# A change to a kernel

A Trainium2 kernel in raw Bass. Each change is traced through the code before it is run; then its result is given, and at the end why.

## The inputs

From the reference program:

~~~python
D_MODEL = 2048
BATCH = 1
SEQ = 256
DEPTH = 1
DEC_BATCH = 8
DEC_SEQ = 1
PAST_LEN = 2048
PAGE_SIZE = 128
N_META = 16
GLA_HEADS = 4
GLA_DK = 128
GLA_DV = 256
GLA_RANK = 16
GLA_TAU = 16.0
GLA_CHUNK = 64
SWA_HEADS = 16
SWA_KV_HEADS = 4
SWA_GROUP = SWA_HEADS // SWA_KV_HEADS
SWA_HD = 64
WINDOW = 128
D_FF = 5632
EPS = 1e-6
GLA_QK = GLA_HEADS * GLA_DK
GLA_V = GLA_HEADS * GLA_DV
SWA_Q = SWA_HEADS * SWA_HD
SWA_KV = SWA_KV_HEADS * SWA_HD
SPLITS = (GLA_QK, GLA_QK, GLA_V, GLA_V, GLA_RANK, SWA_Q, SWA_KV, SWA_KV, D_MODEL, D_MODEL)
IN_PROJ = 2 * GLA_QK + 2 * GLA_V + GLA_RANK + SWA_Q + 2 * SWA_KV + 2 * D_MODEL
kernel_name = "hybrid_gla_swa_macaron_meta_step"
F32 = jnp.float32
_drawn_inputs = setup_inputs
def setup_inputs(seed: int = 0) -> dict:
    key = jax.random.key(seed)
    ks = jax.random.split(key, 32)
    WB = min(WINDOW, PAST_LEN)
    def nrm(k, shape, scale):
        return jax.random.normal(k, shape, F32) * scale
    def gain(k, shape):
        return 1.0 + 0.02 * jax.random.normal(k, shape, F32)
    return {
        "x_prompt": nrm(ks[0], (BATCH, SEQ, D_MODEL), 1.0),
        "x_sample": nrm(ks[1], (DEC_BATCH, DEC_SEQ, D_MODEL), 1.0),
        "cache_meta_k": nrm(ks[2], (DEPTH, DEC_BATCH, N_META, SWA_KV_HEADS, SWA_HD), 1.0),
        "cache_meta_v": nrm(ks[3], (DEPTH, DEC_BATCH, N_META, SWA_KV_HEADS, SWA_HD), 1.0),
        "cache_win_k": nrm(ks[4], (DEPTH, DEC_BATCH, WB, SWA_KV_HEADS, SWA_HD), 1.0),
        "cache_win_v": nrm(ks[5], (DEPTH, DEC_BATCH, WB, SWA_KV_HEADS, SWA_HD), 1.0),
        "state_gla": nrm(ks[6], (DEPTH, DEC_BATCH, GLA_HEADS, GLA_DK, GLA_DV), 1.0),
        "meta_tokens": nrm(ks[7], (N_META, D_MODEL), 1.0),
        "ffn1_norm": gain(ks[8], (DEPTH, D_MODEL)),
        "ffn1_w_in": nrm(ks[9], (DEPTH, D_MODEL, 2 * D_FF), D_MODEL ** -0.5),
        "ffn1_w_out": nrm(ks[10], (DEPTH, D_FF, D_MODEL), D_FF ** -0.5),
        "mix_norm": gain(ks[11], (DEPTH, D_MODEL)),
        "w_in": nrm(ks[12], (DEPTH, D_MODEL, IN_PROJ), D_MODEL ** -0.5),
        "gla_a_up": nrm(ks[13], (DEPTH, GLA_RANK, GLA_QK), GLA_RANK ** -0.5),
        "gla_a_bias": nrm(ks[14], (DEPTH, GLA_QK), 0.1),
        "gla_out_norm": gain(ks[15], (DEPTH, GLA_V)),
        "w_gla_o": nrm(ks[16], (DEPTH, GLA_V, D_MODEL), GLA_V ** -0.5),
        "swa_sinks": nrm(ks[17], (DEPTH, SWA_HEADS), 0.5),
        "w_swa_o": nrm(ks[18], (DEPTH, SWA_Q, D_MODEL), SWA_Q ** -0.5),
        "gate_bias": nrm(ks[19], (DEPTH, 2 * D_MODEL), 0.1),
        "w_out": nrm(ks[20], (DEPTH, D_MODEL, D_MODEL), D_MODEL ** -0.5),
        "ffn2_norm": gain(ks[21], (DEPTH, D_MODEL)),
        "ffn2_w_in": nrm(ks[22], (DEPTH, D_MODEL, 2 * D_FF), D_MODEL ** -0.5),
        "ffn2_w_out": nrm(ks[23], (DEPTH, D_FF, D_MODEL), D_FF ** -0.5),
        "final_norm": gain(ks[24], (D_MODEL,)),
    }
def setup_inputs(seed=0):
    import zlib
    import numpy as np
    out = dict(_drawn_inputs(seed))
    spreads = {}
    factors = {'ffn1_norm': 4.987,
     'gla_out_norm': 59.653,
     'swa_sinks': 64.0,
     'gate_bias': 4.288,
     'ffn2_norm': 21.479,
     'final_norm': 22.479,
     'cache_meta_k': 5.456,
     'cache_meta_v': 4.177,
     'w_swa_o': 3.311}
    for name, (base, spread) in spreads.items():
        noise = np.random.default_rng([zlib.crc32(name.encode()), seed]).standard_normal(out[name].shape)
        drawn = base * np.exp(spread * noise) if base else spread * noise
        out[name] = __import__('jax').numpy.asarray(drawn.astype(out[name].dtype))
    for name, factor in factors.items():
        out[name] = (out[name] * factor).astype(out[name].dtype)
    return out
~~~

## The kernel

This version passes the check below. Parts that the changes do not touch are left out, as marked.

~~~python
from contextlib import ExitStack
import numpy as np
import concourse.bass as bass
from concourse import mybir
ALU = mybir.AluOpType
ACT = mybir.ActivationFunctionType
AX = mybir.AxisListType
F32 = mybir.dt.float32
F32R = mybir.dt.float32r
P = 128
D = 2048
DFF = 5632
KD = D // P
FT = DFF // P
CH = 4
FC = FT // CH
NP_, NS, NM = 256, 8, 16
TR = NP_ + NS
TA = TR + NM
M0 = TR
GH, DK, DV, RANK = 4, 128, 256, 16
# ... lines 22 to 27 left out
GA_COLS = (KD - 1) * RANK + P
# ... lines 29 to 37 left out
W_OUT = MERGE2 + 4
FFN2 = W_OUT + KD // 2
N_PAIRS = FFN2 + FFN_PAIRS
GQ, GK, GV, SQ, SK, SV, KDUP = 0, 4, 8, 16, 24, 26, 28
def build_layer(nc, t):
    ctx = ExitStack()
    with ctx:
        def sb(name, shape, dt=F32):
            return ctx.enter_context(nc.sbuf_tensor(name, shape, dt))
        def sem(name):
            return ctx.enter_context(nc.semaphore(name))
        x_hi = sb("x_hi", [P, KD, TA], F32R)
        x_lo = sb("x_lo", [P, KD, TA], F32R)
# ... lines 51 to 58 left out
        hT = sb("hT", [P, KD, TA])
        proj = sb("proj", [P, 32, TA])
        rstd = sb("rstd", [P, TA])
# ... lines 62 to 64 left out
        s1_hi = y_hi[:, 0:FC * TA].rearrange("p (k t) -> p k t", k=FC)
        s1_lo = y_lo[:, 0:FC * TA].rearrange("p (k t) -> p k t", k=FC)
# ... lines 67 to 69 left out
        gains = sb("gains", [P, 4, KD])
# ... lines 71 to 84 left out
        def at(o, *shape, parts=P):
            n = int(np.prod(shape))
            v = R[0:parts, o:o + n]
            if len(shape) == 2:
                v = v.rearrange("p (a b) -> p a b", a=shape[0])
            if len(shape) == 3:
                v = v.rearrange("p (a b c) -> p a b c", a=shape[0], b=shape[1])
            return v
# ... lines 93 to 99 stand in the diff
        v_meta = at(2240, 256, parts=NM)
        dist0, dist1 = at(2500, 144), at(2644, 272)
        bias_s = at(336, 144)
        sc = at(3060, 2, 4, 272)
        pT = at(5236, 3, 512)
        v_tok = at(1408, 2, 256)
        kT_win = at(3232, NS, 2, WIN + 1)
        kT_meta = at(1024, 2, NS, NM)
        q_pad = at(1280, NS, NH)
        ssc = at(1408, 144)
        sT, sT_meta = at(1552, P), at(1680, P, parts=NM)
        k_new = at(320, 2, NS)
        pTs, pTs_meta = at(1808, P), at(1936, P, parts=NM)
        v_win = proj[:, SK:SK + NS, 0:256]
        v_meta_s = at(3232, NS, 256, parts=NM)
        oT = at(0, 8, TR)
        spl, mnz = at(5300, GH, TA), at(2112, GH, TA)
        bc = mnz
        scan_keep = at(512, TA)
        S = at(3232, GH, DV)
        Pd = at(4256, CK, GH, CK)
        k_tok = at(5280, 512, parts=CP)
        gv_tok = at(5792, 1024, parts=CP)
# ... lines 123 to 126 left out
        mid, edl = hT[:, 0:8, M0:TA], hT[:, 8:16, M0:TA]
        qd, attT = proj[:, 16:24, M0:TA], proj[0:CP, 24:32, M0:TA]
        S0 = R[:, 3136:3136 + 3 * GH * DV].rearrange("p (n h v) -> p n h v", n=3, h=GH)
        osq = [proj[:, 0:4, 0:TR], at(5184, 4, TR)]
        ostd, ors = at(2112, GH, TR), at(3168, GH, TR)
        ow, rsum = at(5184, 4, TR), proj[:, 0:4, 0:TR]
        gb_n, sigb, m1, m2 = (at(5184 + TR * i, TR) for i in range(4))
        r_act, r_sg = a_up[:, 0:TR], gadT[:, 0:TR]
        siga = proj[:, 16:32, 0:TR]
        merged = proj[:, 0:16, 0:TR]
        bank = [ctx.enter_context(nc.psum_tensor(f"bank{i}", [P, 512], F32)) for i in range(8)]
        raw_loaded = [sem("raw_loaded0"), sem("raw_loaded1")]
        hi_split, lo_split = sem("hi_split"), sem("lo_split")
        slab_done, bank_free = sem("slab_done"), sem("bank_free")
        gains_loaded = sem("gains_loaded")
        x_loaded = [sem(f"x_loaded{i}") for i in range(4)]
        consts_loaded, tables_loaded = sem("consts_loaded"), sem("tables_loaded")
        eps_set, acc_zero, sq_done, acc_done = sem("eps_set"), sem("acc_zero"), sem("sq_done"), sem("acc_done")
        sq2_done, acc2_done = sem("sq2_done"), sem("acc2_done")
        xhi_done, xlo_done = sem("xhi_done"), sem("xlo_done")
        sumsq_done, std_done, rstd_done = sem("sumsq_done"), sem("std_done"), sem("rstd_done")
        sig_done, acta_done, s_done, shi_done, slo_done = (
            sem(n) for n in ("sig_done", "acta_done", "s_done", "shi_done", "slo_done"))
        gahi_done, galo_done, gad_done, gadT_done = (
            sem(n) for n in ("gahi_done", "galo_done", "gad_done", "gadT_done"))
        kv_out, kdup_done, vtr_done, vtok_done = (sem(n) for n in ("kv_out", "kdup_done", "vtr_done", "vtok_done"))
        scores_done, sc_done, soft_step, exp_done = (
            sem(n) for n in ("scores_done", "sc_done", "soft_step", "exp_done"))
        p_ready, ptr_done, pT_done, so_done, sohi_done, solo_done = (
            sem(n) for n in ("p_ready", "ptr_done", "pT_done", "so_done", "sohi_done", "solo_done"))
        kwin_loaded, vwin_loaded, vmeta_loaded, knew_done, qpad_done = (
            sem(n) for n in ("kwin_loaded", "vwin_loaded", "vmeta_loaded", "knew_done", "qpad_done"))
        swa_pe, swa_act, swa_dve, win_out = (sem(n) for n in ("swa_pe", "swa_act", "swa_dve", "win_out"))
        scan_loaded, bias_loaded = sem("scan_loaded"), sem("bias_loaded")
        z_done, prep_act, prep_dve = sem("z_done"), sem("prep_act"), sem("prep_dve")
        (g_eb, g_dl, g_edl, g_kd, g_diff, g_exp, g_pk, g_P, g_att, g_attT, g_kt, g_vt, g_ktok, g_vtok,
         g_vbuf, g_qd, g_o, g_oT, g_kv, g_S) = (sem(n) for n in (
            "g_eb", "g_dl", "g_edl", "g_kd", "g_diff", "g_exp", "g_pk", "g_P", "g_att", "g_attT", "g_kt",
            "g_vt", "g_ktok", "g_vtok", "g_vbuf", "g_qd", "g_o", "g_oT", "g_kv", "g_S"))
        state_out, nv_tr, nv_zero, nv_hi, nv_lo = (
            sem(n) for n in ("state_out", "nv_tr", "nv_zero", "nv_hi", "nv_lo"))
        s0_loaded = [sem(f"s0_loaded{i}") for i in range(3)]
        s0_stored = [sem(f"s0_stored{i}") for i in range(3)]
        rhi_done, rlo_done, r_sum = sem("rhi_done"), sem("rlo_done"), sem("r_sum")
        n_pick, n_vbc, n_decay, n_state, n_o, n_oT = (
            sem(n) for n in ("n_pick", "n_vbc", "n_decay", "n_state", "n_o", "n_oT"))
        r_sig, siga_done = sem("r_sig"), sem("siga_done")
        r_done = sem("r_done")
        g_mid, g_emid, g_kq = sem("g_mid"), sem("g_emid"), sem("g_kq")
        on_sq, on_sum, on_std, on_rs, on_w, on_g, ohi_done, olo_done = (
# ... lines 177 to 183 stand in the diff
            return d, s
        def columns(v, width, start=0):
            return slice(v * width + start, (v + 1) * width) if isinstance(v, int) else bass.ds(v * width + start, width - start)
        def pair_cols(u):
# ... lines 188 to 208 left out
        def to_tokens(act, u):
# ... lines 210 to 215 left out
            act.activation(gv_tok[0:n, 0:512], bank[4][0:n, :], ACT.Copy).then_inc(g_vtok, 1)
            act.activation(gv_tok[0:n, 512:], bank[5][0:n, :], ACT.Copy).then_inc(g_vtok, 1)
            act.wait_ge(g_kt, u + 1)
            act.activation(k_tok[0:n, :], bank[3][0:n, :], ACT.Copy).then_inc(g_ktok, 1)
        def out_tile(act, u):
            act.wait_ge(g_o, u)
            act.activation(oT[:, :, pair_cols(u)], bank[2][:, P:P + 8 * CP].rearrange("p (a b) -> p a b", a=8),
                           ACT.Copy).then_inc(g_oT, 1)
        def decay_to_end(dve, u):
            if later(u, 0):
                dve.wait_ge(g_kd, u)
                end = bc[:, :, columns(u - 1, CP, CP - 1)].unsqueeze(1).broadcast_to([P, 2, GH, CK])
                dve.tensor_tensor(halves(edl), end, by_half(bc[:, :, pair_cols(u)]), ALU.subtract).then_inc(g_dl, 1)
            else:
                dve.tensor_tensor(edl[:, 0:GH], bc[:, :, TA - 1:TA].broadcast_to([P, GH, CK]), bc[:, :, M0:TA],
                                  ALU.subtract).then_inc(g_dl, 1)
# ... lines 232 to 240 left out
        def mid_diffs(dve, u):
# ... lines 242 to 245 left out
            dve.tensor_tensor(mid[:, 0:GH], to, bc[:, :, columns(c, CK)], ALU.subtract).then_inc(g_mid, 1)
            dve.tensor_tensor(mid[:, GH:], bc[:, :, columns(c + 1, CK)], to, ALU.subtract).then_inc(g_mid, 1)
# ... lines 248 to 256 left out
        def token_diffs(dve, c):
# ... lines 258 to 260 left out
            dve.tensor_tensor(Pd, by_t(b), by_s(b), ALU.subtract).then_inc(g_diff, 1)
# ... lines 262 to 341 left out
        N_CONST = 12
        @block.sync
        def _(sp):
            def load_slab(src, half, b, kt, first=False):
                if not first:
                    sp.wait_ge(lo_split, 2 * half + b - 1)
                sp.dma_start(raw[:, b, 0:kt * P], src).then_inc(raw_loaded[b], 16)
            def load_pairs(w, half0, pairs, kt, i0=0):
                with sp.Fori(i0, pairs) as i:
                    for b in range(2):
                        load_slab(w[bass.ds(i, 1), b], half0 + i, b, kt)
            def load_tokens(q):
                sp.dma_start(hT[:, 4 * q:4 * q + 4, :], t["xT"][:, 4 * q:4 * q + 4, :]).then_inc(x_loaded[q], 16)
            sp.dma_start(gains[:], t["gains"]).then_inc(gains_loaded, 16)
            load_tokens(0)
            load_slab(t["w1_in"][0:1, 0], 0, 0, KD, first=True)
            for q in range(1, 4):
                load_tokens(q)
            load_slab(t["w1_in"][0:1, 1], 0, 1, KD, first=True)
            for dst, name in ((ones, "c_ones"), (ident, "c_ident"), (band, "c_band"), (gbias, "gbias"),
# ... lines 362 to 364 left out
                sp.dma_start(dst[:] if name != "a_up" else dst, t[name]).then_inc(consts_loaded, 16)
            sp.dma_start(sinks[:], t["sinks"].partition_broadcast(P)).then_inc(consts_loaded, 16)
            sp.dma_start(ga_raw, t["w_ga"]).then_inc(tables_loaded, 16)
            def ffn(w_in, w_out, half0, first=False):
                for c in range(CH):
                    h = half0 + c * (FC + KD // 2)
                    load_pairs(w_in[c * FC:(c + 1) * FC], h, FC, KD, i0=1 if first and c == 0 else 0)
                    load_pairs(w_out[c], h + FC, KD // 2, FC)
            ffn(t["w1_in"], t["w1_out"], 0, first=True)
            sp.dma_start(dist0, t["c_dist0"]).then_inc(tables_loaded, 16)
            sp.dma_start(dist1, t["c_dist1"]).then_inc(tables_loaded, 16)
            load_pairs(t["w_proj"][0:6], SWA_IN, 6, KD)
            load_pairs(t["w_proj"][6:14], GLA_IN, 8, KD)
            load_pairs(t["w_proj"][14:22], GATE_A, 8, KD)
            load_pairs(t["w_proj"][22:26], GLA_R, 4, KD)
            load_pairs(t["w_merge"], GATE_B, KD, KD)
# ... lines 381 to 387 stand in the diff
            sp.wait_ge(win_out, 32)
            sp.wait_ge(state_out, 16)
            for b in range(3):
                sp.wait_ge(s0_stored[b], 16 * len(range(b, NS, 3)))
        @block.gpsimd
        def _(pool):
# ... lines 394 to 404 left out
            for m in range(0, KD, 2):
# ... lines 406 to 408 left out
                add_square(hT[:, m, :], m // 2 + 1, TA, tiles=2)
            def residual_squares(r, half0, T):
                pool.wait_ge(bank_free, 2 * half0)
                zero_acc(r)
                with pool.Fori(0, KD) as m:
                    pool.wait_ge(bank_free, 2 * half0 + m + 1)
                    pool.wait_ge(acc_done, KD * r + m)
                    add_square(hT[:, bass.ds(m, 1), 0:T], KD * r - KD // 2 + m + 1, T)
# ... lines 417 to 453 left out
            with pool.Fori(1, NCP) as u:
# ... lines 455 to 470 left out
            for j in range(8):
# ... lines 472 to 474 left out
                                   ALU.add).then_inc(r_sum, 1)
                pool.wait_ge(r_sum, j + 1)
                pool.wait_ge(on_w, j + 1)
# ... lines 478 to 483 stand in the diff
                act.wait_ge(raw_loaded[b], 16 * (half + 1))
                if not first:
                    act.wait_ge(slab_done, 2 * half + b - 1)
                act.activation(w_hi[:, b, 0:kt * P], raw[:, b, 0:kt * P], ACT.Copy).then_inc(hi_split, 1)
            def tile_hi(r, m, x, T):
                act.activation(x[:, m, 0:T], hT[:, m, 0:T], ACT.Copy,
                               scale=gains[:, r, m]).then_inc(xhi_done, 1)
            def root(r, T):
                act.activation(warm[:], eps[:, 0:1], ACT.Sqrt)
# ... lines 493 to 504 stand in the diff
                            split_hi(half + 1, 1, kt_next)
                        act.wait_ge(s_done, f + 1)
# ... lines 507 to 513 stand in the diff
                    last = c == CH - 1
                    def outer(i, kt_next, split=True):
                        for b in range(2):
                            tile_first = isinstance(i, int)
                            if split and not tile_first:
                                split_hi(h1 + i + 1, b, kt_next)
                            if last and x_next is not None:
                                act.wait_ge(bank_free, 2 * (h1 + i) + b + 1)
                                tile_hi(r_next, bass.ds(2 * i + b, 1), x_next, T)
                            if split and tile_first:
                                split_hi(h1 + i + 1, b, kt_next)
                    with act.Fori(0, KD // 2 - 1) as i:
                        outer(i, FC)
                    outer(KD // 2 - 1, kt_after, split=h1 + KD // 2 < N_PAIRS)
            act.wait_ge(gains_loaded, 16)
            for m in range(KD):
                act.wait_ge(x_loaded[m // 4], 16)
                tile_hi(0, slice(m, m + 1), x_hi, TA)
                if m == 3:
# ... lines 533 to 543 stand in the diff
                    split_hi(SWA_IN + i + 1, b, KD)
            act.wait_ge(bank_free, 2 * GLA_IN)
            for a in range(2):
                for b in range(2):
                    act.activation(proj[64 * b:64 * b + 64, KDUP + a:KDUP + 4:2, :],
                                   proj[64 * a:64 * a + 64, SK:SK + 2, :], ACT.Copy).then_inc(kdup_done, 1)
# ... lines 550 to 556 left out
            def move_pT(u):
# ... lines 558 to 560 left out
                act.activation(pT_meta, bank[5][0:NM, :], ACT.Copy).then_inc(pT_done, 1)
                act.activation(pT[:, 0], bank[6][:], ACT.Copy).then_inc(pT_done, 1)
                src = bank[7] if u % 2 else bank[6]
                act.activation(pT[:, 1 if u % 2 else 2], src[:], ACT.Copy).then_inc(pT_done, 1)
            def out_hi(u):
                g, q0 = u // 2, (u % 2) * WIN
                act.wait_ge(so_done, u + 1)
                for jp in range(2):
                    src = bank[6][0:HD, :].rearrange("p (j e q) -> p e j q", j=2, e=2)[:, jp]
                    act.activation(y3_hi[64 * jp:64 * jp + 64, 8 + 2 * g:10 + 2 * g, q0:q0 + WIN], src,
                                   ACT.Copy).then_inc(sohi_done, 1)
            for u in range(8):
                half = GLA_IN + u
                split_hi(half + 1, 0, KD)
                if u == 0:
                    act.wait_ge(vtr_done, 1)
                    act.activation(v_tok, bank[2][:].rearrange("p (a b) -> p a b", a=2), ACT.Copy).then_inc(vtok_done, 1)
                    act.activation(v_meta, bank[3][0:NM, 0:256], ACT.Copy).then_inc(vtok_done, 1)
                    act.activation(v_new, bank[4][0:NS, 0:256], ACT.Copy).then_inc(vtok_done, 1)
# ... lines 580 to 585 left out
            act.activation(k_new, proj[:, SK:SK + 2, NP_:TR], ACT.Copy).then_inc(knew_done, 1)
            act.wait_ge(qpad_done, 1)
            for gp in range(2):
                for jp in range(2):
# ... lines 590 to 593 left out
                    act.activation(dst, src, ACT.Copy).then_inc(qpad_done, 1)
            def gate_a(half, m):
                act.activation(siga[:, m], siga[:, m], ACT.Sigmoid, bias=gbias[:, 0, m]).then_inc(siga_done, 1)
            for e in range(8):
# ... lines 598 to 615 left out
                if e == 2:
                    act.wait_ge(kwin_loaded, 32)
                    act.wait_ge(knew_done, 1)
                    act.activation(kT_win[:, :, :, WIN].rearrange("p b g -> p g b"), k_new, ACT.Copy).then_inc(knew_done, 1)
                if e == 3:
                    act.wait_ge(swa_pe, 1)
                    act.activation(sT, bank[2][:, 0:P], ACT.Copy).then_inc(swa_act, 1)
                    act.activation(sT_meta, bank[3][0:NM, 0:P], ACT.Copy).then_inc(swa_act, 1)
# ... lines 624 to 631 left out
                if e == 6:
                    act.wait_ge(swa_pe, 3)
                    act.activation(pTs, bank[3][:, 0:P], ACT.Copy).then_inc(swa_act, 1)
                    act.activation(pTs_meta, bank[3][0:NM, P:2 * P], ACT.Copy).then_inc(swa_act, 1)
                    key_decay(act, 1)
            act.wait_ge(swa_pe, 4)
            for gp in range(2):
                for jp in range(2):
                    dst, src = decode_out(gp, jp, y3_hi)
                    act.activation(dst, src, ACT.Copy).then_inc(swa_act, 1)
# ... lines 642 to 661 left out
            def gate_r_slab(half, b, c):
# ... lines 663 to 666 left out
                act.activation(y3_hi[:, slice(m, m + 1) if isinstance(m, int) else bass.ds(m, 1)], r_act,
                               ACT.Copy).then_inc(rhi_done, 1)
            pair_of_slabs(GATE_A + 4, 0, gate_a_slab)
            with act.Fori(1, 4) as v:
                pair_of_slabs(GATE_A + 4 + v, v, gate_a_slab)
            with act.Fori(4, NCP - 1) as v:
                pair_of_slabs(GATE_A + 4 + v, v, gate_r_slab)
            pair_of_slabs(GLA_R + 3, NCP - 1, gate_r_slab, more=False)
            def gate_b(m):
                act.activation(merged[:, m], merged[:, m], ACT.Sigmoid, bias=gbias[:, 1, m:m + 1]).then_inc(sigb_done, 1)
            def pick_token(u):
                if u >= 2:
                    act.wait_ge(n_vbc, u - 1)
                act.activation(pick[:, u % 2], ones[0:32 + NS, :], ACT.Copy,
                               scale=pick_scale[0:32 + NS, u:u + 1]).then_inc(n_pick, 1)
            act.activation(v_split.rearrange("p (a b) -> p a b", a=8),
                           ones[0:32 + NS, :].unsqueeze(1).broadcast_to([32 + NS, 8, P]), ACT.Copy,
                           scale=0.0).then_inc(nv_zero, 1)
            act.wait_ge(nv_tr, 1)
            act.wait_ge(nv_zero, 1)
            for q in range(2):
                act.activation(v_split[0:NS, 512 * q:512 * q + 512], bank[4 + q][0:NS, :], ACT.Copy).then_inc(nv_hi, 1)
            pick_token(0)
# ... lines 690 to 700 stand in the diff
                split_hi(half + 1, b, KD)
                act.wait_ge(bank_free, 2 * half + b + 1)
                gate_b(8 + u)
            act.wait_ge(n_o, NS)
            act.activation(oT[:, :, NP_ + NS - 1], bank[3][:, 0:8], ACT.Copy).then_inc(n_oT, 1)
# ... lines 706 to 710 left out
            for h in range(GH):
# ... lines 712 to 719 left out
                if h:
                    for q in range(2 * h - 2, 2 * h):
                        act.wait_ge(on_g, q + 1)
                        act.activation(y3_hi[:, q], ow[:, q % 4], ACT.Copy).then_inc(ohi_done, 1)
                act.wait_ge(bank_free, 2 * half + b + 1)
                gate_b(4 + h)
            for q in range(2 * GH - 2, 2 * GH):
                act.wait_ge(on_g, q + 1)
                act.activation(y3_hi[:, q], ow[:, q % 4], ACT.Copy).then_inc(ohi_done, 1)
# ... lines 729 to 737 stand in the diff
                act.wait_ge(bank_free, 2 * half + 1)
# ... lines 739 to 747 stand in the diff
                    split_hi(W_OUT + i + 1, b, KD)
                    act.wait_ge(bank_free, 2 * (W_OUT + i) + b + 1)
                    tile_hi(2, bass.ds(2 * i + b, 1), y3_hi, TR)
            for b in range(2):
# ... lines 752 to 759 stand in the diff
            def split_lo(half, b, kt):
                dve.wait_ge(hi_split, 2 * half + b + 1)
                dve.tensor_tensor(w_lo[:, b, 0:kt * P], raw[:, b, 0:kt * P], w_hi[:, b, 0:kt * P].bitcast(F32),
                                  ALU.subtract).then_inc(lo_split, 1)
            def tile_lo(r, m, x, T, n):
                dve.wait_ge(xhi_done, n)
                dve.scalar_tensor_tensor(x[1][:, m, 0:T], hT[:, m, 0:T], gains[:, r, m],
                                         x[0][:, m, 0:T].bitcast(F32), ALU.mult, ALU.subtract).then_inc(xlo_done, 1)
            def inverse(r, T):
# ... lines 769 to 782 stand in the diff
                        dve.tensor_tensor(b_n[:, 0:T], bank[1][:, 0:T], rstd[:, 0:T], ALU.mult).then_inc(bank_free, 1)
                        dve.wait_ge(bank_free, 2 * half + 2)
                        dve.wait_ge(acta_done, f + 1)
                        dve.tensor_tensor(s32[:, 0:T], act_a[:, 0:T], b_n[:, 0:T], ALU.mult).then_inc(s_done, 1)
                        if not last_inner:
                            split_lo(half + 1, 1, kt_next)
                        dve.wait_ge(shi_done, f + 1)
                        dve.tensor_tensor(s_lo[:, bass.ds(i, 1), 0:T], s32[:, 0:T],
# ... lines 791 to 797 stand in the diff
                    last = c == CH - 1
                    def outer(i, kt_next, split=True):
                        for b in range(2):
                            n, m = 2 * (h1 + i) + b, bass.ds(2 * i + b, 1)
                            dve.wait_ge(slab_done, n + 1)
                            dve.scalar_tensor_tensor(hT[:, m, 0:T], bank[b][:, 0:T], 0.5, hT[:, m, 0:T],
                                                     ALU.mult, ALU.add).then_inc(bank_free, 1)
                            tile_first = isinstance(i, int)
                            if split and not tile_first:
                                split_lo(h1 + i + 1, b, kt_next)
                            if last and x_next is not None:
                                tile_lo(r_next, m, x_next, T, KD * r_next + 2 * i + b + 1)
                            if split and tile_first:
                                split_lo(h1 + i + 1, b, kt_next)
                    with dve.Fori(0, KD // 2 - 1) as i:
                        outer(i, FC)
                    outer(KD // 2 - 1, kt_after, split=h1 + KD // 2 < N_PAIRS)
            dve.wait_ge(gains_loaded, 16)
            for m in range(KD):
                tile_lo(0, slice(m, m + 1), (x_hi, x_lo), TA, m + 1)
                if m == 3:
                    split_lo(0, 0, KD)
            split_lo(0, 1, KD)
            dve.tensor_tensor(acc2, hT[:, 1], hT[:, 1], ALU.mult).then_inc(acc2_done, 1)
            for n in range(1, KD // 2):
                dve.tensor_tensor(sq2, hT[:, 2 * n + 1], hT[:, 2 * n + 1], ALU.mult).then_inc(sq2_done, 1)
                dve.wait_ge(sq2_done, n)
# ... lines 825 to 835 stand in the diff
                dve.scalar_tensor_tensor(dst, bank[b][:, 0:T], scale, rstd[:, 0:T], ALU.mult, ALU.mult).then_inc(bank_free, 1)
                split_lo(half + 1, b, KD)
            for i in range(6):
                for b in range(2):
                    T, scale = (TR, HD ** -0.5) if i < 4 else (TA, 1.0)
                    project(SWA_IN + i, b, proj[:, SQ + 2 * i + b, 0:T], scale, T)
                    if i == 0 and b == 0:
                        dve.wait_ge(gad_done, 1)
                        dve.tensor_tensor(gadT[0:RANK], bank[6][0:RANK, 0:TA], rstd[0:RANK, :], ALU.mult).then_inc(gadT_done, 1)
            def soft_max(u):
# ... lines 846 to 858 left out
                dve.tensor_tensor(stat[:, 12:16], sinks[:, 4 * g:4 * g + 4], stat[:, 4:8], ALU.subtract).then_inc(soft_step, 1)
# ... lines 860 to 869 left out
            def out_lo(u):
                g, q0 = u // 2, (u % 2) * WIN
                dve.wait_ge(sohi_done, 2 * u + 2)
                for jp in range(2):
                    src = bank[6][0:HD, :].rearrange("p (j e q) -> p e j q", j=2, e=2)[:, jp]
                    rows, tiles = slice(64 * jp, 64 * jp + 64), slice(8 + 2 * g, 10 + 2 * g)
                    dve.tensor_tensor(y3_lo[rows, tiles, q0:q0 + WIN], src,
                                      y3_hi[rows, tiles, q0:q0 + WIN].bitcast(F32), ALU.subtract).then_inc(solo_done, 1)
# ... lines 878 to 886 left out
            def gate_a(half, b, m):
                dve.wait_ge(slab_done, 2 * half + b + 1)
                dve.tensor_tensor(siga[:, m], bank[b][:, 0:TR], rstd[:, 0:TR], ALU.mult).then_inc(bank_free, 1)
# ... lines 890 to 893 left out
            for e in range(8):
# ... lines 895 to 903 left out
                if e == 4:
# ... lines 905 to 913 left out
                    dve.tensor_tensor(stat[:, 4:5], sink_bh[:], stat[:, 2:3], ALU.subtract).then_inc(swa_dve, 1)
                if e == 5:
# ... lines 916 to 923 left out
                    dve.tensor_tensor(spl, mnz, spl, ALU.subtract).then_inc(prep_dve, 1)
# ... lines 925 to 939 left out
            for gp in range(2):
                for jp in range(2):
                    hi, src = decode_out(gp, jp, y3_hi)
                    lo, _ = decode_out(gp, jp, y3_lo)
                    dve.tensor_tensor(lo, src, hi.bitcast(F32), ALU.subtract).then_inc(swa_dve, 1)
# ... lines 945 to 948 left out
            def scaled(half, b, c, gate):
                dve.wait_ge(slab_done, 2 * half + b + 1)
# ... lines 951 to 977 left out
            def silu_r(m):
# ... lines 979 to 981 left out
                dve.tensor_tensor(y3_lo[:, tile(m)], r_act, y3_hi[:, tile(m)].bitcast(F32), ALU.subtract).then_inc(rlo_done, 1)
# ... lines 983 to 990 left out
            for q in range(2):
                dve.wait_ge(nv_hi, 2)
                dve.tensor_tensor(v_split[32:32 + NS, 512 * q:512 * q + 512], bank[4 + q][0:NS, :],
                                  v_split[0:NS, 512 * q:512 * q + 512].bitcast(F32), ALU.subtract).then_inc(nv_lo, 1)
            new_state(dve, NCP)
            dve.wait_ge(g_vbuf, NCP + 1)
            for u in range(NS):
# ... lines 998 to 1004 left out
                dve.wait_ge(slab_done, 2 * half + b + 1)
                dve.tensor_tensor(merged[:, 8 + u], bank[b][:, 0:TR], rstd[:, 0:TR], ALU.mult).then_inc(bank_free, 1)
# ... lines 1007 to 1015 left out
            def branch_lo(h):
                for j in range(2 * h, 2 * h + 2):
                    dve.wait_ge(ohi_done, j + 1)
                    dve.tensor_tensor(y3_lo[:, j], ow[:, j % 4], y3_hi[:, j].bitcast(F32), ALU.subtract).then_inc(olo_done, 1)
            dve.wait_ge(rlo_done, 8)
            for h in range(GH):
# ... lines 1022 to 1032 left out
                dve.wait_ge(slab_done, 2 * half + b + 1)
                dve.tensor_tensor(merged[:, 4 + h], bank[b][:, 0:TR], rstd[:, 0:TR], ALU.mult).then_inc(bank_free, 1)
                split_lo(half + 1, b, KD)
# ... lines 1036 to 1041 left out
            with dve.Fori(0, 6) as i:
                for b in range(2):
                    n, half = 2 * i + b, MERGE1 + i
                    dve.wait_ge(slab_done, 2 * half + b + 1)
                    dve.tensor_tensor(m1, siga[:, bass.ds(n + 4, 1)], bank[b][:, 0:TR], ALU.mult).then_inc(m_step, 1)
                    dve.tensor_tensor(m2, merged[:, bass.ds(n + 4, 1)], bank[2 + b][:, 0:TR], ALU.mult).then_inc(bank_free, 1)
                    dve.wait_ge(m_step, n + 1)
                    dve.wait_ge(bank_free, 2 * half + b + 1)
# ... lines 1050 to 1059 stand in the diff
                dve.tensor_tensor(gb_n, bank[0][:, 0:TR], rstd[:, 0:TR], ALU.mult).then_inc(bank_free, 1)
# ... lines 1061 to 1067 stand in the diff
                dve.tensor_tensor(m2, sigb, bank[3][:, 0:TR], ALU.mult).then_inc(bank_free, 1)
                dve.wait_ge(m_step, 13 + i)
# ... lines 1070 to 1076 stand in the diff
                m = bass.ds(2 * i + b, 1)
                dve.wait_ge(slab_done, 2 * (W_OUT + i) + b + 1)
                dve.tensor_tensor(hT[:, m, 0:TR], bank[b][:, 0:TR], hT[:, m, 0:TR], ALU.add).then_inc(bank_free, 1)
                if not tile_first:
                    split_lo(W_OUT + i + 1, b, KD)
                tile_lo(2, m, (y3_hi, y3_lo), TR, 2 * KD + 2 * i + b + 1)
                if tile_first:
                    split_lo(W_OUT + i + 1, b, KD)
            with dve.Fori(0, KD // 2 - 1) as i:
                for b in range(2):
# ... lines 1087 to 1096 stand in the diff
        def _(pe):
            def product(out, b, ks, x, T, n, ready=None, beside=None):
                pe.wait_ge(hi_split, n + 1)
                for k in ks:
                    if ready is not None:
                        ready(k)
# ... lines 1103 to 1113 left out
            def slab(half, b, kt, x, T, ready=None, first=False, beside=None):
                if not first:
                    pe.wait_ge(bank_free, 2 * half + b - 1)
                product(bank[b][:, 0:T], b, range(kt), x, T, 2 * half + b, ready, beside).then_inc(slab_done, 1)
            def sum_squares(r, T):
                pe.wait_ge(acc_done, KD * (r + 1))
                if r == 0:
                    pe.wait_ge(consts_loaded, 16 * N_CONST)
# ... lines 1122 to 1124 left out
            def tiles_of_norm(r):
                def ready(k):
                    pe.wait_ge(xlo_done, KD * r + k + 1)
                return ready
            def ffn(half0, f0, x, s, T, r):
                for c in range(CH):
                    h0 = half0 + c * (FC + KD // 2)
                    i0 = 0
                    if c == 0:
                        slab(h0, 0, KD, x, T, ready=tiles_of_norm(r), first=half0 == 0)
                        if r:
                            sum_squares(r, T)
                        slab(h0, 1, KD, x, T, first=half0 == 0)
                        if not r:
                            sum_squares(r, T)
                        i0 = 1
                    with pe.Fori(i0, FC) as i:
                        for b in range(2):
                            slab(h0 + i, b, KD, x, T)
                    h1 = h0 + FC
                    slab(h1, 0, FC, s, T, ready=lambda k: pe.wait_ge(slo_done, f0 + c * FC + k + 1))
                    slab(h1, 1, FC, s, T)
                    with pe.Fori(1, KD // 2) as i:
                        for b in range(2):
                            slab(h1 + i, b, FC, s, T)
# ... lines 1150 to 1205 left out
            for u in range(8):
                T = TR if u < 2 else TA
# ... lines 1208 to 1321 left out
            def branches(half, b, ready=None):
# ... lines 1323 to 1325 left out
                product(bank[b][:, 0:TR], b, range(8), y, TR, n, ready).then_inc(slab_done, 1)
            pe.wait_ge(solo_done, 16)
            pe.wait_ge(on_std, GH)
            branches(MERGE1, 0, ready=lambda k: pe.wait_ge(olo_done, k + 1))
            branches(MERGE1, 1)
            with pe.Fori(1, 6) as i:
                for b in range(2):
                    branches(MERGE1 + i, b)
            for i in range(4):
                slab(MERGE2 + i, 0, KD, x, TR)
# ... lines 1336 to 1342 stand in the diff
                    slab(W_OUT + i, b, KD, x, TR)
            ffn(FFN2, FT, y, x, TR, 2)
            sum_squares(3, TR)
# ... lines 1346 to 1350 left out
def kernel(**inputs):
# ... lines 1352 to 1360 left out
    for n in ("1", "2"):
        w = _slabs(_np, x[f"ffn{n}_w_in"][0], KD)
        a[f"w{n}_in"] = con(w.reshape(2, FT, P, ROW).transpose(1, 0, 2, 3))
        w = x[f"ffn{n}_w_out"][0].reshape(CH, FC, P, KD, P).transpose(0, 3, 2, 1, 4)
        a[f"w{n}_out"] = con(w).reshape(CH, KD // 2, 2, P, FC * P)
# ... lines 1366 to 1371 left out
    a["w_ga"] = cat([w_ga, _np.zeros((P, GA_COLS - KD * RANK), w.dtype)], 1)
# ... lines 1373 to 1428 left out
~~~

## The check

Each version is built for the chip and then run in the instruction-level simulator with its race detector on. The run must end, and the outputs must be finite and agree with the reference within bounds. A version can fail by a data race, a semaphore race, a deadlock, NaN or inf, wrong values, a read of memory that it has not written, or a refusal by the build. The simulator fills memory that was never written with NaN and refuses most reads of bytes that still belong to an earlier tile.

## Change 1, to the kernel above

~~~diff
--- before.py
+++ after.py
@@ -93,7 +93,7 @@
         a_n, sig, act_a, b_n, s32 = (at(TA * i, TA) for i in range(5))
         acc, sq, std = (at(TA * i, TA) for i in range(5, 8))
         acc2, sq2 = act_a, b_n
-        ga_raw = at(2240, GA_COLS)
+        ga_raw = at(3060, GA_COLS)
         stat = at(256, 64)
         v_new = at(0, 256, parts=NS)
         pT_meta = at(512, 512, parts=NM)
@@ -177,7 +177,7 @@
             sem(n) for n in ("on_sq", "on_sum", "on_std", "on_rs", "on_w", "on_g", "ohi_done", "olo_done"))
         sigb_done, m_step, merged_done, mhi_done, mlo_done = (
             sem(n) for n in ("sigb_done", "m_step", "merged_done", "mhi_done", "mlo_done"))
-        y_done, y_out = sem("y_done"), sem("y_out")
+        y_done, y_gain, y_last, y_out = (sem(n) for n in ("y_done", "y_gain", "y_last", "y_out"))
         def decode_out(gp, jp, dst):
             d = dst[64 * jp:64 * jp + 64, 8:16, NP_:TR].rearrange("p (g a j) b -> p a b g j", g=2, a=2)[:, gp]
             s = bank[2][64 * gp:64 * gp + 64, 0:P].rearrange("p (b g a j e) -> p a e b g j", b=NS, g=2, a=2, j=2)[:, gp, jp]
@@ -381,7 +381,10 @@
             load_pairs(t["w_o"], W_OUT, KD // 2, KD)
             ffn(t["w2_in"], t["w2_out"], FFN2)
             for q in range(4):
-                sp.wait_ge(y_done, 4 * q + 4)
+                if q < 3:
+                    sp.wait_ge(y_done, 4 * q + 4)
+                else:
+                    sp.wait_ge(y_last, 4)
                 sp.dma_start(t["yT"][:, 4 * q:4 * q + 4, :], hT[:, 4 * q:4 * q + 4, 0:TR]).then_inc(y_out, 16)
             sp.wait_ge(y_out, 64)
             sp.wait_ge(kv_out, 32)
@@ -478,6 +481,14 @@
                 pool.tensor_tensor(ow[:, j % 4], ow[:, j % 4], rsum[:, j % 4], ALU.mult).then_inc(on_g, 1)
             residual_squares(2, W_OUT, TR)
             residual_squares(3, N_PAIRS - KD // 2, TR)
+            for m in range(KD - 4, KD):
+                h = hT[:, m, 0:TR]
+                pool.tensor_tensor(h, h, gains[:, 3, m:m + 1].broadcast_to([P, TR]), ALU.mult).then_inc(y_gain, 1)
+            pool.wait_ge(rstd_done, 4)
+            for m in range(KD - 4, KD):
+                h = hT[:, m, 0:TR]
+                pool.wait_ge(y_gain, m - KD + 5)
+                pool.tensor_tensor(h, h, rstd[:, 0:TR], ALU.mult).then_inc(y_last, 1)
         @block.scalar
         def _(act):
             def split_hi(half, b, kt, first=False):
@@ -493,12 +504,14 @@
                 act.wait_ge(sumsq_done, r + 1)
                 act.activation(std[:, 0:T], bank[7][:, 0:T], ACT.Sqrt, bias=eps[:, 0:1],
                                scale=1.0 / D).then_inc(std_done, 1)
-            def ffn(half0, f0, s_hi, T, r_next=None, x_next=None, kt_after=KD):
+            def ffn(half0, f0, s_hi, T, r, r_next=None, x_next=None, kt_after=KD):
                 for c in range(CH):
                     h0 = half0 + c * (FC + KD // 2)
-                    def inner(i, kt_next, last_inner=False):
+                    def inner(i, kt_next, last_inner=False, first=False):
                         half, f = h0 + i, f0 + c * FC + i
                         split_hi(half + 1, 0, kt_next)
+                        if first:
+                            root(r, T)
                         act.wait_ge(bank_free, 2 * half + 1)
                         act.activation(sig[:, 0:T], a_n[:, 0:T], ACT.Sigmoid).then_inc(sig_done, 1)
                         if not last_inner:
@@ -507,7 +520,9 @@
                         act.activation(s_hi[:, bass.ds(i, 1), 0:T], s32[:, 0:T], ACT.Copy).then_inc(shi_done, 1)
                         if last_inner:
                             split_hi(half + 1, 1, kt_next)
-                    with act.Fori(0, FC - 1) as i:
+                    if c == 0:
+                        inner(0, KD, first=True)
+                    with act.Fori(1 if c == 0 else 0, FC - 1) as i:
                         inner(i, KD)
                     inner(FC - 1, FC, last_inner=True)
                     h1 = h0 + FC
@@ -533,11 +548,9 @@
                     split_hi(0, 0, KD, first=True)
             split_hi(0, 1, KD, first=True)
             act.wait_ge(eps_set, 1)
-            root(0, TA)
-            act.wait_ge(consts_loaded, 16 * N_CONST)
+            ffn(0, 0, s1_hi, TA, 0, 1, x_hi)
             act.wait_ge(tables_loaded, 16)
             act.activation(ga_hi, ga_raw, ACT.Copy).then_inc(gahi_done, 1)
-            ffn(0, 0, s1_hi, TA, 1, x_hi)
             root(1, TA)
             for i in range(6):
                 for b in range(2):
@@ -690,11 +703,11 @@
             out_tile(act, NCP)
             for u in range(NS):
                 half, b = GATE_B + u // 2, u % 2
+                if u + 1 < NS:
+                    pick_token(u + 1)
                 act.wait_ge(s0_loaded[u % 3], 16 * (u // 3 + 1))
                 for h in range(GH):
                     act.activation(S0[:, u % 3, h], S0[:, u % 3, h], ACT.Copy, scale=a_smp[:, h, u:u + 1]).then_inc(n_decay, 1)
-                if u + 1 < NS:
-                    pick_token(u + 1)
                 if u:
                     act.wait_ge(n_o, u)
                     act.activation(oT[:, :, NP_ + u - 1], bank[3][:, 0:8], ACT.Copy).then_inc(n_oT, 1)
@@ -729,9 +742,9 @@
             with act.Fori(0, 6) as i:
                 for b in range(2):
                     split_hi(MERGE1 + i + 1, b, KD)
-            def merged_hi(q):
-                act.wait_ge(merged_done, 4 * q if q else KD)
-                act.activation(x_hi[:, 4 * q:4 * q + 4, 0:TR], merged[:, 4 * q:4 * q + 4, :], ACT.Copy).then_inc(mhi_done, 1)
+            def merged_hi(k0, k1, n):
+                act.wait_ge(merged_done, n)
+                act.activation(x_hi[:, k0:k1, 0:TR], merged[:, k0:k1, :], ACT.Copy).then_inc(mhi_done, 1)
             for i in range(4):
                 half = MERGE2 + i
                 split_hi(half + 1, 0, KD)
@@ -739,9 +752,10 @@
                 act.activation(sigb, gb_n, ACT.Sigmoid, bias=gbias[:, 1, i:i + 1]).then_inc(sigb_done, 1)
                 if i == 3:
                     for q in range(1, 4):
-                        merged_hi(q)
+                        merged_hi(4 * q, 4 * q + 4, 4 * q)
+                    merged_hi(0, 3, KD - 1)
                 if i == 3:
-                    merged_hi(0)
+                    merged_hi(3, 4, KD)
                 split_hi(half + 1, 1, KD)
             with act.Fori(0, KD // 2 - 1) as i:
                 for b in range(2):
@@ -752,8 +766,7 @@
                 act.wait_ge(bank_free, 2 * FFN2 - 1 + b)
                 tile_hi(2, slice(KD - 2 + b, KD - 1 + b), y3_hi, TR)
                 split_hi(FFN2, b, KD)
-            root(2, TR)
-            ffn(FFN2, FT, x_hi, TR)
+            ffn(FFN2, FT, x_hi, TR, 2)
             root(3, TR)
         @block.vector
         def _(dve):
@@ -769,14 +782,18 @@
                 dve.wait_ge(std_done, r + 1)
                 dve.reciprocal(rstd[:, 0:T], std[:, 0:T]).then_inc(rstd_done, 1)
                 dve.wait_ge(rstd_done, r + 1)
-            def ffn(half0, f0, s_hi, s_lo, T, r_next=None, x_next=None, kt_after=KD):
+            def ffn(half0, f0, s_hi, s_lo, T, r, r_next=None, x_next=None, kt_after=KD):
                 for c in range(CH):
                     h0 = half0 + c * (FC + KD // 2)
-                    def inner(i, kt_next, last_inner=False):
+                    def inner(i, kt_next, last_inner=False, first=False):
                         half, f = h0 + i, f0 + c * FC + i
+                        if first:
+                            split_lo(half + 1, 0, kt_next)
+                            inverse(r, T)
                         dve.wait_ge(slab_done, 2 * half + 1)
                         dve.tensor_tensor(a_n[:, 0:T], bank[0][:, 0:T], rstd[:, 0:T], ALU.mult).then_inc(bank_free, 1)
-                        split_lo(half + 1, 0, kt_next)
+                        if not first:
+                            split_lo(half + 1, 0, kt_next)
                         dve.wait_ge(sig_done, f + 1)
                         dve.tensor_tensor(act_a[:, 0:T], a_n[:, 0:T], sig[:, 0:T], ALU.mult).then_inc(acta_done, 1)
                         dve.wait_ge(slab_done, 2 * half + 2)
@@ -791,7 +808,9 @@
                                           s_hi[:, bass.ds(i, 1), 0:T].bitcast(F32), ALU.subtract).then_inc(slo_done, 1)
                         if last_inner:
                             split_lo(half + 1, 1, kt_next)
-                    with dve.Fori(0, FC - 1) as i:
+                    if c == 0:
+                        inner(0, KD, first=True)
+                    with dve.Fori(1 if c == 0 else 0, FC - 1) as i:
                         inner(i, KD)
                     inner(FC - 1, FC, last_inner=True)
                     h1 = h0 + FC
@@ -825,11 +844,10 @@
                 dve.wait_ge(acc2_done, n)
                 dve.tensor_tensor(acc2, acc2, sq2, ALU.add).then_inc(acc2_done, 1)
                 dve.wait_ge(acc2_done, n + 1)
-            inverse(0, TA)
-            dve.wait_ge(consts_loaded, 16 * N_CONST)
+            ffn(0, 0, s1_hi, s1_lo, TA, 0, 1, (x_hi, x_lo))
             dve.wait_ge(gahi_done, 1)
             dve.tensor_tensor(ga_lo, ga_raw, ga_hi.bitcast(F32), ALU.subtract).then_inc(galo_done, 1)
-            ffn(0, 0, s1_hi, s1_lo, TA, 1, (x_hi, x_lo))
+            dve.wait_ge(consts_loaded, 16 * N_CONST)
             inverse(1, TA)
             def project(half, b, dst, scale, T):
                 dve.wait_ge(slab_done, 2 * half + b + 1)
@@ -1050,10 +1068,10 @@
                     dve.tensor_tensor(merged[:, bass.ds(n + 4, 1)], m1, m2, ALU.add).then_inc(merged_done, 1)
                     split_lo(half + 1, b, KD)
                     dve.wait_ge(merged_done, n + 1)
-            def merged_lo(q):
-                dve.wait_ge(mhi_done, q if q else 4)
-                dve.tensor_tensor(x_lo[:, 4 * q:4 * q + 4, 0:TR], merged[:, 4 * q:4 * q + 4, :],
-                                  x_hi[:, 4 * q:4 * q + 4, 0:TR].bitcast(F32), ALU.subtract).then_inc(mlo_done, 1)
+            def merged_lo(k0, k1, n):
+                dve.wait_ge(mhi_done, n)
+                dve.tensor_tensor(x_lo[:, k0:k1, 0:TR], merged[:, k0:k1, :], x_hi[:, k0:k1, 0:TR].bitcast(F32),
+                                  ALU.subtract).then_inc(mlo_done, 1)
             for i in range(4):
                 half = MERGE2 + i
                 dve.wait_ge(slab_done, 2 * half + 1)
@@ -1061,7 +1079,8 @@
                 split_lo(half + 1, 0, KD)
                 if i == 3:
                     for q in range(1, 4):
-                        merged_lo(q)
+                        merged_lo(4 * q, 4 * q + 4, q)
+                    merged_lo(0, 3, 4)
                 dve.wait_ge(slab_done, 2 * half + 2)
                 dve.tensor_tensor(m1, siga[:, i], bank[1][:, 0:TR], ALU.mult).then_inc(m_step, 1)
                 dve.wait_ge(sigb_done, 13 + i)
@@ -1070,7 +1089,7 @@
                 dve.wait_ge(bank_free, 2 * half + 2)
                 dve.tensor_tensor(merged[:, i], m1, m2, ALU.add).then_inc(merged_done, 1)
                 if i == 3:
-                    merged_lo(0)
+                    merged_lo(3, 4, 5)
                 split_lo(half + 1, 1, KD)
                 dve.wait_ge(merged_done, 13 + i)
             def residual(i, b, tile_first=False):
@@ -1087,10 +1106,9 @@
                     residual(i, b)
             for b in range(2):
                 residual(KD // 2 - 1, b, tile_first=True)
-            inverse(2, TR)
-            ffn(FFN2, FT, x_hi, x_lo, TR)
+            ffn(FFN2, FT, x_hi, x_lo, TR, 2)
             inverse(3, TR)
-            for m in range(KD):
+            for m in range(KD - 4):
                 dve.scalar_tensor_tensor(hT[:, m, 0:TR], hT[:, m, 0:TR], gains[:, 3, m:m + 1], rstd[:, 0:TR],
                                          ALU.mult, ALU.mult).then_inc(y_done, 1)
         @block.tensor
@@ -1336,7 +1354,7 @@
                 branches(MERGE2 + i, 1)
             pe.wait_ge(bank_free, 2 * W_OUT - 1)
             product(bank[0][:, 0:TR], 0, (*range(4, KD), *range(4)), x, TR, 2 * W_OUT,
-                    ready=lambda k: pe.wait_ge(mlo_done, k // 4 or 4)).then_inc(slab_done, 1)
+                    ready=lambda k: pe.wait_ge(mlo_done, 5 if k == 3 else k // 4 or 4)).then_inc(slab_done, 1)
             slab(W_OUT, 1, KD, x, TR)
             with pe.Fori(1, KD // 2) as i:
                 for b in range(2):
~~~

### Trace

1. Hunks in order.
- `ga_raw` moves from R column 2240 to 3060.
- Semaphores `y_gain` and `y_last` appear; SP stores q=3 after `y_last` 4.
- Pool scales tiles 12..15 of `hT`.
- ACT `ffn` gains `r`, peels trip 0 of c=0 and runs `root` there.
- ACT's early `root(0)`, `consts_loaded` wait, `tables_loaded` wait and `ga_hi` copy are reordered: the last two follow FFN1, the consts wait is gone.
- `pick_token(u+1)` precedes the S0 decay.
- `merged_hi` and `merged_lo` split tiles 0..3 into 0..2 and 3, so `mhi_done` and `mlo_done` run to 5.
- DVE gets the same peel with `inverse` inside; `ga_lo` and the consts wait follow FFN1; the final loop stops at tile 11.
- PE's `ready` waits for 5 at k=3.

2. Space for `ga_raw`. TR=264, TA=280, GA_COLS=15*16+128=368. `std` is columns 1960..2239. Old `ga_raw` was 2240..2607; new is 3060..3427. `dist0` is 2500..2643 and `dist1` is 2644..2915. With the copy moved after FFN1, the old place would have met `dist0`; the new place does not. FFN scratch ends at 2240. `sc` (from 3060), `S0`, `kT_win` and `S` overlap 3060..3427 but belong to later stages. Definitions in lines 71 to 84 are left out.

3. Peeled trip, FFN1, ACT. `split_hi(1, 0)` needs `raw_loaded[0]` >= 32. SP's load for half 1, b=0 waits `lo_split` >= 1, given by `split_lo(0, 0)`. It also needs `slab_done` >= 1, the first slab, which needs no rstd. `root(0)` then waits `sumsq_done` 1; PE reaches it after slab (0,1), whose splits precede the peel on both engines. DVE does `split_lo(1, 0)` on `hi_split` 3, then `inverse(0)`, then `slab_done` 1. No cycle. Middle trips use Fori 1..9, and trip 10 stays static, so f still runs 0..10 for the chunk.

4. Peeled trip, FFN2. `split_hi(FFN2+1, 0)` needs `slab_done` 2*FFN2+1. That slab has its splits from the residual loops, and `sum_squares(2)` follows it on PE. Its raw load waits `lo_split` 2*FFN2+1, given by `split_lo(FFN2, 0)` in the last residual. The call arguments match: r=0, r_next=1 for FFN1 and r=2 for FFN2. It closes.

5. Does dropping ACT's consts wait expose `gbias`? DVE waits `consts_loaded` 16*N_CONST before any `project`. ACT waits `bank_free` 2*GLA_IN before `gate_a`, so the order is inherited through DVE's increments.

6. `tables_loaded`. Three DMAs increment it by 16: `ga_raw`, `dist0`, `dist1`. In the passing code ACT waits 16 before FFN1. SP can only issue `dist0` after the FFN1 slab loads, the later of them gated by `lo_split`, and those later splits follow that ACT wait. Only the `ga_raw` DMA could then meet it.

7. In the new order ACT runs all of `ffn(0, 0, ...)` and then `act.wait_ge(tables_loaded, 16)`. FFN1 has 4*(11+8)=76 pairs. SP's last FFN1 load, half 75, b=1, waits `lo_split` >= 2*75+1-1=150, which DVE reaches while FFN1 is still running. SP then issues `dist0` and `dist1` with no further wait. ACT's last `outer` even consumes slab half 76, loaded behind both of them. So all three DMAs may have added to the semaphore by the time ACT waits for 16.

8. Does anything order completion of the `ga_raw` DMA before the `dist` DMAs? The printed SP code has no wait on `tables_loaded` between them; the `raw_loaded` waits concern other DMAs. The Trainium skill's DMA page says that completion is not FIFO per issuing engine, that each engine posts its own +1, and that with two DMAs on one semaphore the later one's early completions can fill the count. The value 16 can thus be made from `dist0`, `dist1` or a mixture, with part of `ga_raw` formally not landed. In time the `ga_raw` DMA is very old by then, so the numbers would probably be right, but the wait no longer identifies its increment. This is a semaphore race; the unordered `ga_raw` read is its consequence. The kernel elsewhere gives some loads their own semaphore, such as `x_loaded[q]` and `gains_loaded`.

9. Pool tail. `residual_squares(3, ...)` waits `bank_free` for every tile, so DVE's last writes of `hT` are ordered before the in-place products. `y_gain` waits are 1 at m=12 and 4 at m=15, matching one increment per product. `rstd_done` 4 comes from `inverse(3)`, which needs only Pool work already done. Operands are SBUF, legal for Pool, and the broadcast is [P,1] to [P,264]. `y_done` reaches 12 and SP waits 4, 8, 12, then `y_last` 4. Clean.

10. `pick_token(u+1)` waits `n_vbc` >= u, meaning broadcasts 0..u-1. By then ACT has finished its iteration u-1, including decay u-1. At u=0 there is no wait, and slot 1 is not token 0's slot. The PE lines are left out; no printed line shows a cycle.

11. Merged split. At i=3 ACT waits `merged_done` 4, 8, 12, then 15, given by i=2; DVE's `merged_lo(0, 3, 4)` therefore gets `mhi_done` 4 before it makes tile 3. After `merged_done` 16 come `mhi_done` 5 and `mlo_done` 5. PE waits 1..3 for k=4..15, 4 for k=0..2 and 5 for k=3. The old x_hi's last reader, slab (MERGE2+3, 0), is covered by `bank_free` 2*half+1. Correct.

12. Weighing. The peels, the Pool tail and the merged split hold. One fault stands: the `tables_loaded` wait for 16, moved past the point where the two `dist` DMAs may increment the same semaphore. It needs no rare schedule to be unordered. The forecast is a semaphore race reported at that wait; a pass remains possible if the detector treats DMAs of one queue as ordered.

Verdict before the run: it fails with a semaphore race (chance of passing: 20 in 100).

### Result

The version passed the check.

## Why change 1 passed

A near version produced NaN or inf:

~~~text
NonfiniteError: unnamed has 26 nonfinite elements, 0.07254464285714286%
~~~

From that version to this one:

~~~diff
--- before.py
+++ after.py
@@ -94,5 +94,5 @@
         acc, sq, std = (at(TA * i, TA) for i in range(5, 8))
         acc2, sq2 = act_a, b_n
-        ga_raw = at(2240, GA_COLS)
+        ga_raw = at(3060, GA_COLS)
         stat = at(256, 64)
         v_new = at(0, 256, parts=NS)
~~~

The risky place is `ga_raw`, whose copy into `ga_hi` and difference into `ga_lo` now follow FFN1. SP issues `dist0` and `dist1` when the FFN1 slab loads are out, with no wait on those reads. `ga_raw = at(3060, GA_COLS)` covers 3060..3427, clear of `dist0` (2500..2643), `dist1` (2644..2915) and the FFN scratch ending at 2240. The rule comes from the code: a buffer read later must not overlap what is loaded meanwhile.

The near version kept 2240..2607. The real weights fill KD*RANK = 256 columns, 2240..2495; `dist0` falls on 2500..2607, which is only zero padding. If k tile k takes the 128 columns from 16k, as GA_COLS suggests (the product's lines are left out), tiles 9 to 15 reach into that padding, and it supplies only output rows that are not used, since only `bank[6][0:RANK, ...]` is read. 26 nonfinite at 0.0725446% gives 35840 = 128*280 elements, the shape [P, TA]. So the nonfinite values likely appeared in that product's output, from distance constants in place of zeros; the message names no tensor, and the constants are not printed.

Before the change ACT copied and DVE subtracted `ga_raw` ahead of the splits inside `ffn`, and SP's later loads wait on `lo_split`, so the old address was safe.

On a chip. No chip run of this version is shown, and a pass in the simulator leaves that open.

The trace in hindsight. The forecast was wrong. Step 8 went wrong: "the wait no longer identifies its increment". It assumed that nothing orders the `ga_raw` DMA before `dist0`. Printed code does so indirectly. From half 1 on, the slab loads follow `ga_raw` on SP, and ACT's `act.wait_ge(raw_loaded[b], 16 * (half + 1))` needs all 16 engines' increments. The Trainium skill's DMA page makes each increment a strongly ordered write, landing after every earlier write from that engine. With 128-partition transfers (likely 16 engines each), a full count on a slab issued after `ga_raw` means that its data and its own 16 increments have landed. SP's `lo_split` waits then hold `dist0` back until that has happened. The value 16 is thus reached before the other two DMAs exist. The page's warning concerns DMAs in flight together. The pass agrees, though it does not show how the checker orders DMAs. Step 7 set out the `lo_split` waits without drawing that conclusion. Step 12's "It needs no rare schedule to be unordered" rests on step 8 and falls with it. Step 2 found the overlap with `dist0`, but did not note that only padding is hit.

To carry over. When a read of a staged buffer moves past later loads, check the buffer's columns, padding included, against those loads' destinations. For a shared DMA semaphore, check whether completed intermediate loads on the same engines already force the earlier DMA's full count.
